# A change to a kernel

A Trainium2 kernel in raw Bass for eight cores. Each change is traced through the code before it is run; then its result is given, and at the end why.

## The inputs

From the reference program:

~~~python
D_MODEL = 2048
BATCH = 8
SEQ = 2048
DEPTH = 1
RET_HEADS = 4
RET_HEAD_DIM = 256
RET_WIDTH = RET_HEADS * RET_HEAD_DIM
RET_CHUNK = 128
RET_ROPE_THETA = 10000.0
MOBA_HEADS = 8
MOBA_HEAD_DIM = 128
MOBA_WIDTH = MOBA_HEADS * MOBA_HEAD_DIM
MOBA_BLOCK = 256
MOBA_TOPK = 3
MOBA_Q_CHUNK = 64
ROPE_THETA = 500000.0
ROT_DIM = MOBA_HEAD_DIM // 4
D_FF = 5632
CONV_WIDTH = 3
EPS = 1e-6
IN_SIZES = (RET_WIDTH, RET_WIDTH, RET_WIDTH, RET_WIDTH,
            MOBA_WIDTH, MOBA_WIDTH, MOBA_WIDTH,
            D_MODEL, D_MODEL)
IN_TOTAL = sum(IN_SIZES)
def setup_inputs(seed: int = 0) -> dict:
    key = jax.random.key(seed)
    ks = jax.random.split(key, 14)
    f32 = jnp.float32
    def normal(k, shape, scale):
        return jax.random.normal(k, shape, f32) * scale
    def gain(k, shape):
        return 1.0 + 0.05 * jax.random.normal(k, shape, f32)
    return {
        "x": jax.random.normal(ks[0], (BATCH, SEQ, D_MODEL), f32),
        "attn_norm_w": gain(ks[1], (DEPTH, D_MODEL)),
        "w_in": normal(ks[2], (DEPTH, D_MODEL, IN_TOTAL), D_MODEL ** -0.5),
        "ret_norm_w": gain(ks[3], (DEPTH, RET_WIDTH)),
        "w_ret_up": normal(ks[4], (DEPTH, RET_WIDTH, D_MODEL), RET_WIDTH ** -0.5),
        "w_moba_up": normal(ks[5], (DEPTH, MOBA_WIDTH, D_MODEL), MOBA_WIDTH ** -0.5),
        "w_out": normal(ks[6], (DEPTH, D_MODEL, D_MODEL), D_MODEL ** -0.5),
        "ffn_norm_w": gain(ks[7], (DEPTH, D_MODEL)),
        "w_ffn_up": normal(ks[8], (DEPTH, D_MODEL, 2 * D_FF), D_MODEL ** -0.5),
        "conv_w": normal(ks[9], (DEPTH, CONV_WIDTH, 2 * D_FF), CONV_WIDTH ** -0.5),
        "conv_b": normal(ks[10], (DEPTH, 2 * D_FF), 0.01),
        "w_ffn_down": normal(ks[11], (DEPTH, D_FF, D_MODEL), D_FF ** -0.5),
        "final_norm_w": gain(ks[12], (D_MODEL,)),
    }
~~~

## The kernel

This version passes the check below. Parts that the changes do not touch are left out, as marked.

~~~python
import math
from contextlib import ExitStack
import numpy as np
import ml_dtypes
import concourse.bass as bass
import concourse.mybir as mybir
from concourse.bass_utils import run_bass_kernel_spmd
F32 = mybir.dt.float32
BF16 = mybir.dt.bfloat16
AF = mybir.ActivationFunctionType
ALU = mybir.AluOpType
AX = mybir.AxisListType
S = 2048
D = 2048
NT = 16
KC = 16
# ... lines 17 to 32 left out
    def mark(self, *event):
        self.n += self.step
        self.counts[event] = self.n
        return self.sem, self.step
    def also(self, *event):
        self.counts[event] = self.n
    def at(self, *event):
        return self.sem, (self.counts[event] if self.final else 1)
class Kern:
    pass
def _consts():
    c = {}
    bf = ml_dtypes.bfloat16
    c["c_ident"] = np.eye(128, dtype=np.float32).astype(bf)
    c["c_ones"] = np.ones((128, 128), np.float32).astype(bf)
    c["c_cm"] = np.where(np.arange(128)[None, :] <= np.arange(128)[:, None], 0.0, -1e30).astype(bf)
    pos = np.arange(S, dtype=np.float64)
    inv = 500000.0 ** (-np.arange(0, 32, 2, dtype=np.float64) / 32.0)
    ang = (pos[None, :].astype(np.float32) * inv[:, None].astype(np.float32)).astype(np.float32).astype(np.float64)
    c["c_mcos"] = np.concatenate([np.cos(ang)] * 4, 0).astype(np.float32)
    c["c_msin"] = np.concatenate([-np.sin(ang), np.sin(ang)] * 2, 0).astype(np.float32)
    pastneg = np.zeros((128, 16, 8), np.float32)
    past01 = np.zeros((128, 16, 8), np.float32)
    ownneg = np.full((128, 16, 8), -1e30, np.float32)
# ... lines 57 to 68 left out
    inv_r = 10000.0 ** (-np.arange(0, 256, 2, dtype=np.float64) / 256.0)
    ang_r = (pos[None, :].astype(np.float32) * inv_r[:, None].astype(np.float32)).astype(np.float32).astype(np.float64)
    c["c_rcos"] = np.cos(ang_r).astype(np.float32)
    c["c_rsin"] = np.sin(ang_r).astype(np.float32)
    rdt = np.zeros((128, 4, 128), np.float64)
    rzeta = np.zeros((128, 4), np.float64)
    repsq = np.zeros((128, 4, 512), np.float64)
    kk_ = np.arange(128, dtype=np.float64)
    gch = np.zeros((4,), np.float64)
    for h in range(4):
        lg = np.log1p(-np.exp2(-5.0 - h))
        causal = (kk_[:, None] <= kk_[None, :])
        rdt[:, h, :] = np.where(causal, np.exp(-lg * (kk_[:, None] + 1.0)) / 16.0, 0.0)
        rzeta[:, h] = np.exp(lg * (127.0 - kk_)) / 16.0
        eq = EPS / np.exp(2.0 * lg * (kk_ + 1.0))
        repsq[:, h, :] = np.tile(eq, 4)[None, :]
        gch[h] = np.exp(lg * 128.0)
    c["c_rdt"] = rdt.astype(np.float32)
    c["c_rzeta"] = rzeta.astype(np.float32)
    c["c_repsq"] = repsq.astype(np.float32)
# ... lines 89 to 99 left out
def lay(nc, k, base, specs):
    for name, shape, dtype in specs:
        k.tile[name] = nc.alloc_sbuf_tensor_at(name, list(shape), dtype, offset=base)
# ... lines 103 to 107 left out
def place_tiles(nc, k):
    k.tile = {}
    r = lay(nc, k, 16512, [("ident", [128, 128], BF16), ("ones", [128, 128], BF16), ("epst", [128, 1], F32)])
    a = lay(nc, k, r, ring("wring", NW, [128, KC, 128], BF16))
    h = lay(nc, k, a, [("hT", [128, KC, S], BF16)])
    f = lay(nc, k, h, [("m_cos", [64, S], F32), ("m_sin", [64, S], F32), ("m_cm", [128, 128], BF16),
                       ("m_pastneg", [128, 128], F32), ("m_past01", [128, 128], F32), ("m_ownneg", [128, 128], F32)]
            + ring("m_R", 2, [64, S], F32) + [("m_P", [64, S], F32)] + ring("m_qT", 2, [128, S], BF16)
# ... lines 116 to 118 left out
    lay(nc, k, f, [("m_qT2", [128, S], BF16), ("m_kT2", [128, S], BF16), ("m_vtok2", [128, NT, 130], BF16)]
        + ring("m_E", 2, [128, S], BF16) + ring("m_ET", 3, [128, 1024], BF16) + ring("m_oq", 2, [128, NT, 128], BF16)
        + ring("m_oout", 2, [128, S], BF16) + [
        ("m_s1", [128, 128], F32), ("m_cmp", [128, 1024], BF16), ("m_rank", [128, 128], F32)]
        + ring("m_selb", 2, [128, 128], F32) + ring("m_bm", 2, [128, 8], F32) + ring("m_max", 2, [128, 1], F32)
        + ring("m_bias", 2, [128, 8], F32) + [("m_seen", [128, 8], F32), ("m_km32", [128, 8], F32)]
        + ring("m_kmb", 2, [128, 8], BF16) + ring("m_rec", 2, [128, 3], F32))
# ... lines 126 to 135 left out
    m = lay(nc, k, w, [("o_wout0", [128, KC, 512], BF16), ("o_wout1", [128, KC, 512], BF16)])
    lay(nc, k, m, [("o_mgt0", [128, 14 * 128], BF16), ("o_mgt1", [128, 14 * 128], BF16)])
    lay(nc, k, a, [("h2T", [128, KC, S], BF16)])
    lay(nc, k, h, [("o_wout2", [128, KC, 512], BF16), ("o_wout3", [128, KC, 512], BF16)]
# ... lines 140 to 154 left out
    k.psum_full = one("psum_full")
    k.act_out = one("act_out")
    k.dve_out = one("dve_out")
# ... lines 158 to 177 left out
def weight_plan(k):
    d = k.dram
    plan = []
    for h in range(8):
        for what, off in (("mq", OFF_MQ), ("mk", OFF_MK), ("mv", OFF_MV)):
            plan.append(((what, h), d["w_in"], off // 128 + h, KC))
    for h in range(4):
        for what, off in (("rq", OFF_RQ), ("rk", OFF_RK), ("rv", OFF_RV), ("rg", OFF_RG)):
            for c in range(2):
                plan.append(((what, h, c), d["w_in"], off // 128 + h * 2 + c, KC))
    for c in range(KC):
        plan.append((("gr", c), d["w_in"], OFF_GR // 128 + c, KC))
        plan.append((("gm", c), d["w_in"], OFF_GM // 128 + c, KC))
        plan.append((("ru", c), d["w_ret_up"], c, 8))
        plan.append((("mu", c), d["w_moba_up"], c, 8))
    for c in range(NFF):
        plan.append((("fa", c), d["w_ffn_up"], c, KC))
        plan.append((("fb", c), d["w_ffn_up"], NFF + c, KC))
    k.w_plan = plan
    k.w_index = {key: i for i, (key, _, _, _) in enumerate(plan)}
def moba_units():
    start = [(what, h, j) for j in range(4) for h in range(2) for what in ("mq", "mk", "mv")]
    start += [("mq", 2, j) for j in range(4)] + [("bs", 0, 0)]
    heads = []
    for h in range(8):
        own = [(what, h + 2, j) for what in ("mq", "mk", "mv") for j in range(4)] if h + 2 < 8 else []
        own = own[4:] if h == 0 else own
        if h + 1 < 8:
            own.insert(min(3, len(own)), ("bs", h + 1, 0))
        heads.append(own)
    return start, heads
START_UNITS = moba_units()[0]
HEAD_UNITS = moba_units()[1]
UNIT_AT = {u: n for n, u in enumerate(START_UNITS + [u for own in HEAD_UNITS for u in own])}
UNIT_OF = {n: u for u, n in UNIT_AT.items()}
# ... lines 213 to 224 stand in the diff
    return [sum(u % NT // 4 + 1 for u in range(g)) for g in range(NG + 1)]
CHUNK = first_chunks()
def bank_fills():
    fills = []
    for s in range(NG + 2):
        if 1 <= s <= NG:
            fills += [("E", s - 1, f) for f in range((s - 1) % NT // 8 + 1)]
        if s % NT == 10 and s < NG:
            fills.append(("O", s // NT, 0))
        if s % NT == 1 and s > NT:
            fills.append(("O", s // NT - 1, 1))
    return {x: n for n, x in enumerate(fills)}
FILL_AT = bank_fills()
E_FILL = {x: n for n, x in enumerate(x for x in FILL_AT if x[0] == "E")}
def o_fill(s):
    if s % NT == 10 and s < NG:
        return "O", s // NT, 0
    return ("O", s // NT - 1, 1) if s % NT == 1 and s > NT else None
def unit_free(engine, k, n):
    if n >= 2:
        what, h, j = UNIT_OF[n - 2]
        if what == "mv":
            engine.wait_ge(*k.act_out.at("mv", h, j))
        elif what == "bs":
            engine.wait_ge(*k.dve_out.at("m_s1", h))
        else:
            engine.wait_ge(*k.dve_out.at("m_rr", what, h, j))
def pe_weights(pe, k, *key):
    i = k.w_index[key]
    pe.wait_ge(*k.w_in[i % NW].at(*key))
    return k.tile[f"wring{i % NW}"]
def pe_norm_tile(pe, k, t):
    xn = k.tile[f"p_xn{t % 2}"]
    pe.wait_ge(*k.dve_out.at("p_xn", t))
    for half in range(2):
        bank = 2 + 2 * (t % 2) + half
        pv = k.ps[bank][:].bitcast(BF16)
        if t >= 2:
            pe.wait_ge(*(k.dve_out if half else k.act_out).at("p_hT", t - 2, half))
        for c8 in range(8):
            c = half * 8 + c8
            mm = pe.transpose(pv[:, c8 * 128:(c8 + 1) * 128], xn[:, c * 128:(c + 1) * 128], k.tile["ident"][:])
        mm.then_inc(*k.psum_full.mark("p_tr", t, half))
def pe_norm(pe, k):
    pe.wait_ge(*k.const_in.at("ident"))
    done = 0
    for s in range(20):
        if s < NT:
            pe_norm_tile(pe, k, s)
        while done < 24 and 2 * done < 3 * (s - 3):
            what, h, j = START_UNITS[done]
# ... lines 276 to 286 stand in the diff
        mm = pe.matmul(k.ps[bank][:, :], wt[:, kc, :], acts[:, kc, j * 512:(j + 1) * 512],
                       start=(kc == 0), stop=(kc == nk - 1))
    return mm
def pe_unit(pe, k, unit, part):
    what, h, j = unit
    T, n = k.tile, UNIT_AT[unit]
    bank = n % 2
    if part == 0:
        unit_free(pe, k, n)
    if what == "bs":
        pe.wait_ge(*k.dve_out.at("m_rot", h))
        pe.wait_ge(*k.dve_out.at("m_kmb", h))
        for t in range(NT):
            mm = pe.matmul(k.ps[bank][:, t * 8:(t + 1) * 8], T[f"m_qT{h % 3}"][:, t * 128:(t + 1) * 128],
                           T[f"m_kmb{h % 2}"][:, 0:8], start=True, stop=True)
        mm.then_inc(*k.psum_full.mark(*unit))
# ... lines 303 to 317 stand in the diff
def pe_moba_s(pe, k, g, c):
    T, h, t = k.tile, g // NT, g % NT
    n = CHUNK[g] + c
    bank = 2 + n % 4
    lo, hi = 512 * c, min(512 * (c + 1), 128 * (t + 1))
    if n >= 4:
        pe.wait_ge(*k.act_out.at("m_exp", n - 4))
    else:
        pe.wait_ge(*k.act_out.at("p_hT", NT - 1, 0))
        pe.wait_ge(*k.dve_out.at("p_hT", NT - 1, 1))
    if t == 0:
        pe.wait_ge(*k.dve_out.at("m_rot", h))
    last = c == t // 4
    mm = pe.matmul(k.ps[bank][:, 0:hi - lo], T[f"m_qT{h % 3}"][:, t * 128:(t + 1) * 128], T[f"m_kT{h % 3}"][:, lo:hi],
                   start=True, stop=not last)
    if last:
        mm = pe.matmul(k.ps[bank][:, hi - lo - 128:hi - lo], T["ident"][:], T["m_cm"][:], start=False, stop=True)
    mm.then_inc(*k.psum_full.mark("m_S", n))
def pe_moba_t(pe, k, g, f):
    t, e = g % NT, FILL_AT["E", g, f]
    hi = min(8 * f + 8, t + 1)
    pv = k.ps[6][:].bitcast(BF16)
    pe.wait_ge(*k.act_out.at("m_exp", CHUNK[g] + (hi - 1) // 4))
    if e >= 1:
        pe.wait_ge(*k.act_out.at("m_et", e - 1))
    for i in range(8 * f, hi):
        mm = pe.transpose(pv[:, i % 8 * 128:(i % 8 + 1) * 128], k.tile[f"m_E{g % 2}"][:, i * 128:(i + 1) * 128],
                          k.tile["ident"][:])
    mm.then_inc(*k.psum_full.mark("m_T", e))
def pe_moba_pv(pe, k, g, f):
    T, h, t = k.tile, g // NT, g % NT
    pe.wait_ge(*k.act_out.at("m_et", FILL_AT["E", g, f]))
    if f == 0:
        if t == 0:
            pe.wait_ge(*k.act_out.at("mv", h, 3))
            pe.wait_ge(*k.dve_out.at("m_vone"))
        if t % 3 == 0 and g > 0:
            pe.wait_ge(*k.dve_out.at("m_oq", g - 1))
    ef = E_FILL["E", g, f]
    o = k.ps[7][:, t % 3 * 129:t % 3 * 129 + 129]
    for i in range(8 * f, min(8 * f + 8, t + 1)):
        mm = pe.matmul(o, T[f"m_ET{ef % 3}"][:, i % 8 * 128:(i % 8 + 1) * 128], T[f"m_vtok{h % 3}"][:, i, 0:129],
                       start=(i == 0), stop=(i == t))
    mm.then_inc(*k.psum_full.mark("m_PV", ef))
    if f == t // 8:
        k.psum_full.also("m_O", g)
def pe_moba_otr(pe, k, h, half):
    e = FILL_AT["O", h, half]
    pv = k.ps[6][:].bitcast(BF16)
    pe.wait_ge(*k.dve_out.at("m_oq", h * NT + (15 if half else 8)))
    pe.wait_ge(*k.act_out.at("m_et", e - 1))
    for t8 in range(8):
        mm = pe.transpose(pv[:, t8 * 128:(t8 + 1) * 128], k.tile[f"m_oq{h % 2}"][:, half * 8 + t8, :], k.tile["ident"][:])
    mm.then_inc(*k.psum_full.mark("m_T", e))
def pe_moba(pe, k):
    pe.wait_ge(*k.moba_in.at("all"))
# ... lines 374 to 397 stand in the diff
def pe_ret_pair(pe, k, h, what, before):
    w0, w1 = pe_weights(pe, k, what, h, 0), pe_weights(pe, k, what, h, 1)
    for j in range(4):
        base = 2 * (j % 2)
        if j >= 2:
            pe.wait_ge(*(k.dve_out if what in ("rq", "rk") else k.act_out).at(what, h, j - 2))
        elif before is not None:
            pe.wait_ge(*(k.dve_out if before in ("rq", "rk") else k.act_out).at(before, h, j + 2))
        elif h >= 1:
            pe.wait_ge(*k.dve_out.at("r_or", h - 1, 3))
        pe_project(pe, k, w0, base, j, k.tile["hT"])
        pe_project(pe, k, w1, base + 1, j, k.tile["hT"]).then_inc(*k.psum_full.mark(what, h, j))
    k.psum_full.also("used", what, h, 0)
    k.psum_full.also("used", what, h, 1)
def pe_ret_tok(pe, k, h):
    T = k.tile
    for what, src in (("r_kTok", "r_kT"), ("r_vtok", "r_vT")):
        for g in range(4):
# ... lines 416 to 422 left out
            for t4 in range(4):
                for c in range(2):
                    n = t4 * 2 + c
                    t = g * 4 + t4
                    mm = pe.transpose(pv[:, n * 128:(n + 1) * 128], T[src][:, c, t * 128:(t + 1) * 128], T["ident"][:])
            mm.then_inc(*k.psum_full.mark(what, h, g))
def pe_ret_a(pe, k, h, n):
    T, st = k.tile, n % 2
# ... lines 431 to 435 left out
    for c in range(2):
        mm = pe.matmul(k.ps[st][:, 0:128], T["r_kT"][:, c, cs], T["r_qT"][:, c, cs], start=(c == 0), stop=(c == 1))
    mm.then_inc(*k.psum_full.mark("r_S", h, n))
    if n < NT - 1:
        if n >= 2:
            pe.wait_ge(*k.dve_out.at("r_W", h, n - 2))
        for c in range(2):
            mm = pe.matmul(k.ps[2 + st][:, c * 256:(c + 1) * 256], T["r_kTok"][:, n, c * 128:(c + 1) * 128],
                           T["r_vtok"][:, n, :], start=True, stop=True)
        mm.then_inc(*k.psum_full.mark("r_KV", h, n))
def pe_ret_b(pe, k, h, n):
    T, st = k.tile, n % 2
# ... lines 448 to 451 left out
    elif h >= 1:
# ... lines 453 to 455 left out
    for ec in range(2):
        reg = k.ps[4 + st][:, ec * 128:(ec + 1) * 128]
        mm = pe.matmul(reg, T["r_vtok"][:, n, ec * 128:(ec + 1) * 128], T[f"r_PT{st}"][:], start=True, stop=(n == 0))
        if n > 0:
            for c in range(2):
                mm = pe.matmul(reg, T[f"r_Wb{st}"][:, c * 256 + ec * 128:c * 256 + (ec + 1) * 128], T["r_qT"][:, c, cs],
                               start=False, stop=(c == 1))
    mm.then_inc(*k.psum_full.mark("r_O", h, n))
def pe_ret(pe, k):
    T = k.tile
    pe.wait_ge(*k.act_out.at("end", "moba"))
    pe.wait_ge(*k.dve_out.at("end", "moba"))
    for h in range(4):
# ... lines 469 to 479 left out
        for j in range(4):
# ... lines 481 to 484 left out
            for c in range(2):
                mm = pe.matmul(k.ps[j][:, :], T["ones"][:], T["r_vT"][:, c, sl], start=(c == 0), stop=(c == 1))
            mm.then_inc(*k.psum_full.mark("r_ssq", h, j))
    k.psum_full.also("end", "ret")
def pe_merge(pe, k):
    T = k.tile
# ... lines 491 to 495 left out
    for c in range(KC):
        ws = [pe_weights(pe, k, what, c) for what in ("gr", "gm", "ru", "mu")]
        for j in range(4):
# ... lines 499 to 502 left out
            gate = pe_project(pe, k, ws[0], base, j, T["hT"])
            if j == 3:
                gate.then_inc(*k.psum_full.mark("used", "gr", c))
            pe_project(pe, k, ws[1], base + 1, j, T["hT"]).then_inc(*k.psum_full.mark("g_gate", it))
# ... lines 507 to 517 left out
def pe_out_tr(pe, k, t):
    T = k.tile
    pe.wait_ge(*k.dve_out.at("o_xn", t))
    for half in range(2):
        bank = 4 + 2 * (t % 2) + half
        pv = k.ps[bank][:].bitcast(BF16)
        if t >= 2:
            pe.wait_ge(*k.act_out.at("o_h2T", t - 2, half))
        for c8 in range(8):
            c = half * 8 + c8
            mm = pe.transpose(pv[:, c8 * 128:(c8 + 1) * 128], T["o_xn"][:, c * 128:(c + 1) * 128], T["ident"][:])
        mm.then_inc(*k.psum_full.mark("o_tr", t, half))
def pe_out(pe, k):
    T = k.tile
    pe.wait_ge(*k.act_out.at("end", "merge"))
    for n, (t, cg) in enumerate(OUT_ORDER):
        bank = n % 4
        if n < 4:
            pe.wait_ge(*k.dve_out.at("g_tt", 4 * KC - 2))
# ... lines 537 to 540 left out
        if n == 0:
            pe.wait_ge(*k.dve_out.at("g_mg", 4 * (KC - 1) - 1))
        for kc in range(KC):
            if kc < 14:
                lhsT = T[f"o_mgt{t % 3}"][:, kc * 128:(kc + 1) * 128]
            else:
                lhsT = T[f"g_mgc{kc % 2}"][:, t * 128:(t + 1) * 128]
            if n == 0 and kc == 15:
                pe.wait_ge(*k.dve_out.at("end", "merge"))
            mm = pe.matmul(k.ps[bank][:, :], lhsT, T[f"o_wout{cg}"][:, kc, :], start=(kc == 0), stop=(kc == KC - 1))
        mm.then_inc(*k.psum_full.mark("o_mm", t, cg))
        if (t, cg) == (2, 3):
            pe_out_tr(pe, k, 0)
        elif t == 3 and cg == 1:
            pe_out_tr(pe, k, 1)
        elif t == 3 and cg == 3:
            pe_out_tr(pe, k, 2)
        elif t >= 4 and cg == 2:
            pe_out_tr(pe, k, t - 1)
    k.psum_full.also("end", "out")
def pe_ffn_up(pe, k):
    T = k.tile
    for c in range(NFF):
        wa, wb = pe_weights(pe, k, "fa", c), pe_weights(pe, k, "fb", c)
        for j in range(4):
            for ab, wt in enumerate((wa, wb)):
# ... lines 567 to 571 left out
                elif g < 4:
# ... lines 573 to 575 left out
                pe_project(pe, k, wt, g % 8, j, T["h2T"]).then_inc(*k.psum_full.mark("f_up", g))
# ... lines 577 to 599 left out
def pe_ffn_down(pe, k):
    T = k.tile
    for n, (half, t, q) in enumerate(DOWN):
# ... lines 603 to 611 left out
        for kc in range(NH):
            mm = pe.matmul(k.ps[n % 8][:, :], gt[:, kc * 128:(kc + 1) * 128], T[f"d_wd{w}"][:, kc, :],
                           start=(kc == 0), stop=(kc == NH - 1))
        mm.then_inc(*k.psum_full.mark("d_mm", n))
# ... lines 616 to 630 left out
def norm_evict(k, t, half):
    pv = k.ps[2 + 2 * (t % 2) + half][:].bitcast(BF16)
    out = k.tile["hT"][:, half * 8:(half + 1) * 8, t * 128:(t + 1) * 128]
    return out, pv.rearrange("p (c n) -> p c n", n=128)
def act_norm(act, k):
    T = k.tile
# ... lines 637 to 641 left out
            if s >= 1:
                act.wait_ge(*k.act_out.at("p_ss", s - 1))
            if s >= 2:
                act.wait_ge(*k.psum_full.at("p_tr", s - 2, 1))
            act_rms(act, k, "p", s, T[f"p_xt{s % 4}"], T[f"p_xn{s % 2}"])
        if 1 <= s <= NT:
            out, pv = norm_evict(k, s - 1, 0)
            act.wait_ge(*k.psum_full.at("p_tr", s - 1, 0))
            act.activation(out=out, in_=pv, func=AF.Copy).then_inc(*k.act_out.mark("p_hT", s - 1, 0))
        while done < 24 and 2 * done < 3 * (s - 4):
            act_unit(act, k, START_UNITS[done])
            done += 1
    k.act_out.also("end", "norm")
    for unit in START_UNITS[done:]:
        act_unit(act, k, unit)
def act_unit(act, k, unit):
    what, h, j = unit
    T, ps = k.tile, k.ps[UNIT_AT[unit] % 2]
    if what == "bs":
        return
    act.wait_ge(*k.psum_full.at(*unit))
    if h == 2 and j == 0 and what == "mq":
        act.wait_ge(*k.dve_out.at("end", "norm"))
        act.wait_ge(*k.psum_full.at("p_tr", NT - 1, 1))
    if what == "mv":
        if h >= 3 and j == 0:
            act.wait_ge(*k.psum_full.at("m_O", (h - 3) * NT + NT - 1))
        act.activation(out=T[f"m_vtok{h % 3}"][:, 4 * j:4 * j + 4, 0:128],
                       in_=ps[:, :].rearrange("p (t n) -> p t n", n=128), func=AF.Copy).then_inc(*k.act_out.mark(*unit))
    else:
        if h >= 3 and j == 0:
            act.wait_ge(*k.psum_full.at("m_S", CHUNK[(h - 2) * NT] - 1))
        act.activation(out=T[f"m_{what[1]}T{h % 3}"][:, j * 512:(j + 1) * 512], in_=ps[:, :], func=AF.Copy).then_inc(
# ... lines 675 to 681 stand in the diff
    act.wait_ge(*k.dve_out.at("m_bias", g))
    if g >= 2:
        act.wait_ge(*k.psum_full.at("m_T", FILL_AT["E", g - 2, (g - 2) % NT // 8]))
    for n in range(t // 2 + 1):
        c = n // 2
        bank = k.ps[2 + (CHUNK[g] + c) % 4]
        lo, hi = 256 * n, min(256 * (n + 1), 128 * (t + 1))
        a = act.activation(out=k.tile[f"m_E{g % 2}"][:, lo:hi], in_=bank[:, lo - 512 * c:hi - 512 * c], func=AF.Exp,
                           bias=k.tile[f"m_bias{g % 2}"][:, n:n + 1], scale=SCALE)
        if n % 2 == 1 or n == t // 2:
            a.then_inc(*k.act_out.mark("m_exp", CHUNK[g] + c))
def act_moba_et(act, k, g, f):
    e, ef = FILL_AT["E", g, f], E_FILL["E", g, f]
    width = (min(8 * f + 8, g % NT + 1) - 8 * f) * 128
    act.wait_ge(*k.psum_full.at("m_T", e))
    if ef >= 3:
        act.wait_ge(*k.psum_full.at("m_PV", ef - 3))
    act.activation(out=k.tile[f"m_ET{ef % 3}"][:, 0:width], in_=k.ps[6][:].bitcast(BF16)[:, 0:width],
                   func=AF.Copy).then_inc(*k.act_out.mark("m_et", e))
def act_moba_otr(act, k, h, half):
    e = FILL_AT["O", h, half]
    act.wait_ge(*k.psum_full.at("m_T", e))
    if half == 0 and h >= 2:
        act.wait_ge(*k.om_out[h % 2].at(h - 2))
    act.activation(out=k.tile[f"m_oout{h % 2}"][:, half * 1024:(half + 1) * 1024], in_=k.ps[6][:].bitcast(BF16),
                   func=AF.Copy).then_inc(*k.act_out.mark("m_et", e))
    k.act_out.also("m_oout", h, half)
def act_moba(act, k):
    for s in range(NG + 2):
# ... lines 711 to 721 stand in the diff
            act_moba_otr(act, k, *o_fill(s)[1:])
    k.act_out.also("end", "moba")
def act_ret(act, k):
    T = k.tile
    act.wait_ge(*k.psum_full.at("end", "moba"))
    act.wait_ge(*k.dve_out.at("end", "moba"))
    act.wait_ge(*k.om_out[0].at("end"))
    act.wait_ge(*k.om_out[1].at("end"))
    act.wait_ge(*k.const_in.at("ret"))
    for h in range(4):
        for what, dst, func in (("rv", "r_vT", AF.Copy), ("rg", "r_gs", AF.Silu)):
            if h >= 1 and what == "rv":
                act.wait_ge(*k.dve_out.at("r_or", h - 1, 3))
            for j in range(4):
# ... lines 736 to 759 left out
def act_merge(act, k):
    T = k.tile
# ... lines 762 to 764 left out
    for it in range(4 * KC):
# ... lines 766 to 780 left out
    T = k.tile
# ... lines 782 to 790 left out
def act_ffn_up(act, k):
    T = k.tile
    act.wait_ge(*k.psum_full.at("end", "out"))
    act.wait_ge(*k.const_in.at("ffn"))
    for c in range(NFF):
        for j in range(4):
            n = 4 * c + j
            for ab in range(2):
# ... lines 799 to 804 left out
                elif j == 0:
# ... lines 806 to 824 left out
    T = k.tile
# ... lines 826 to 843 left out
def dve_norm(dve, k):
    T = k.tile
# ... lines 846 to 854 left out
            dve_rstd(dve, k, "p", s, T[f"p_xt{s % 4}"], T["p_wbc"], T[f"p_xn{s % 2}"]).then_inc(
                *k.dve_out.mark("p_xn", s))
        if 1 <= s <= NT:
            out, pv = norm_evict(k, s - 1, 1)
            dve.wait_ge(*k.psum_full.at("p_tr", s - 1, 1))
            dve.tensor_copy(out=out, in_=pv).then_inc(*k.dve_out.mark("p_hT", s - 1, 1))
            if s == NT:
                k.dve_out.also("end", "norm")
        while done < 24 and 2 * done < 3 * (s - 4):
            dve_unit(dve, k, START_UNITS[done])
            done += 1
    for unit in START_UNITS[done:24]:
        dve_unit(dve, k, unit)
def v3(ap2d):
    return ap2d.rearrange("p (t n) -> p t n", n=8)
def dve_unit(dve, k, unit):
    what, h, j = unit
    if what == "bs":
        dve_moba_select(dve, k, h)
    elif what != "mv":
        lo = 32 * (what == "mk")
        dve.wait_ge(*k.act_out.at(*unit))
        if h >= 2 and j == 0:
            dve.wait_ge(*k.dve_out.at("m_rot", h - 2))
        dve.tensor_copy(out=k.tile[f"m_R{h % 2}"][lo:lo + 32, j * 512:(j + 1) * 512],
                        in_=k.ps[UNIT_AT[unit] % 2][0:32, :]).then_inc(*k.dve_out.mark("m_rr", what, h, j))
def dve_rotate(dve, k, h, part):
    T, R, P = k.tile, k.tile[f"m_R{h % 2}"], k.tile["m_P"]
    if part == 0:
        dve.wait_ge(*k.dve_out.at("m_rr", "mk", h, 3))
        dve.wait_ge(*k.swap_in.at(h))
        dve.tensor_tensor(out=R[:], in0=R[:], in1=T["m_cos"][:], op=ALU.mult).then_inc(*k.dve_out.mark("m_rcos", h))
    elif part == 1:
        dve.tensor_tensor(out=P[:], in0=P[:], in1=T["m_sin"][:], op=ALU.mult).then_inc(*k.dve_out.mark("m_rsin", h))
    elif part < 4:
        lo = 32 * (part - 2)
        dve.wait_ge(*k.dve_out.at("m_rsin", h))
        dve.tensor_tensor(out=T[f"m_{'qk'[part - 2]}T{h % 3}"][0:32, :], in0=R[lo:lo + 32, :], in1=P[lo:lo + 32, :],
                          op=ALU.add).then_inc(*k.dve_out.mark("m_rot", h))
    else:
        dve.wait_ge(*k.dve_out.at("m_rot", h))
        if h >= 1:
            dve.wait_ge(*k.dve_out.at("m_kmb", h - 1))
        dve.tensor_reduce(out=T["m_km32"][:, 0:8], in_=T[f"m_kT{h % 3}"][:, :].rearrange("p (n s) -> p n s", s=256),
                          axis=AX.X, op=ALU.add).then_inc(*k.dve_out.mark("m_km32", h))
        dve.wait_ge(*k.dve_out.at("m_km32", h))
        if h >= 2:
            dve.wait_ge(*k.psum_full.at("bs", h - 2, 0))
        dve.tensor_scalar(out=T[f"m_kmb{h % 2}"][:], in0=T["m_km32"][:], scalar1=1.0 / 256.0, scalar2=None,
                          op0=ALU.mult).then_inc(*k.dve_out.mark("m_kmb", h))
def dve_moba_select(dve, k, h):
    T = k.tile
    s1, cmpt, rank, selb = T["m_s1"], T["m_cmp"], T["m_rank"], T[f"m_selb{h % 2}"]
    dve.wait_ge(*k.psum_full.at("bs", h, 0))
    if h >= 1:
        dve.wait_ge(*k.dve_out.at("m_selb", h - 1))
    dve.tensor_tensor(out=s1[:], in0=k.ps[UNIT_AT["bs", h, 0] % 2][:, 0:128], in1=T["m_pastneg"][:], op=ALU.add).then_inc(
        *k.dve_out.mark("m_s1", h))
    dve.wait_ge(*k.dve_out.at("m_s1", h))
    dve.tensor_tensor(out=cmpt[:].rearrange("p (t n m) -> p t n m", n=8, m=8),
                      in0=v3(s1[:]).unsqueeze(2).to_broadcast([128, NT, 8, 8]),
                      in1=v3(s1[:]).unsqueeze(3).to_broadcast([128, NT, 8, 8]), op=ALU.is_gt).then_inc(
        *k.dve_out.mark("m_cmp", h))
    dve.wait_ge(*k.dve_out.at("m_cmp", h))
    dve.tensor_reduce(out=v3(rank[:]), in_=cmpt[:].rearrange("p (t n m) -> p t n m", n=8, m=8), axis=AX.X,
                      op=ALU.add).then_inc(*k.dve_out.mark("m_rank", h))
    dve.wait_ge(*k.dve_out.at("m_rank", h))
    dve.scalar_tensor_tensor(out=rank[:], in0=rank[:], scalar=3.0, in1=T["m_past01"][:], op0=ALU.is_lt,
                             op1=ALU.mult).then_inc(*k.dve_out.mark("m_best", h))
    dve.wait_ge(*k.dve_out.at("m_best", h))
    if h >= 2:
        dve.wait_ge(*k.dve_out.at("m_bias", (h - 1) * NT - 1))
    dve.scalar_tensor_tensor(out=selb[:], in0=rank[:], scalar=1e30, in1=T["m_ownneg"][:], op0=ALU.mult,
                             op1=ALU.add).then_inc(*k.dve_out.mark("m_selb", h))
def dve_moba_max(dve, k, g):
    T, h, t = k.tile, g // NT, g % NT
# ... lines 931 to 935 left out
    for c in range(t // 4 + 1):
        bank = k.ps[2 + (CHUNK[g] + c) % 4]
# ... lines 938 to 940 left out
        if whole:
            dve.tensor_reduce(out=bm[:, 2 * c:2 * c + whole],
                              in_=bank[:, 0:256 * whole].rearrange("p (n s) -> p n s", s=256), axis=AX.X,
                              op=ALU.max).then_inc(*k.dve_out.mark("m_bm", g, 2 * c))
        if width % 256:
            dve.tensor_reduce(out=bm[:, 2 * c + whole:2 * c + whole + 1], in_=bank[:, 256 * whole:width], axis=AX.X,
# ... lines 947 to 953 left out
    dve.tensor_tensor(out=T["m_seen"][:, 0:nb], in0=bm[:, 0:nb], in1=selb, op=ALU.add).then_inc(
# ... lines 955 to 963 left out
def dve_moba_norm(dve, k, g):
    T, h, t = k.tile, g // NT, g % NT
# ... lines 966 to 971 left out
    dve.reciprocal(rec[:, 0:n], o[:, :, 128]).then_inc(*k.dve_out.mark("m_rec", g))
    dve.wait_ge(*k.dve_out.at("m_rec", g))
    if h >= 2 and t == 2:
        dve.wait_ge(*k.psum_full.at("m_T", FILL_AT["O", h - 2, 1]))
    dve.tensor_tensor(out=T[f"m_oq{h % 2}"][:, t + 1 - n:t + 1, :], in0=o[:, :, 0:128],
                      in1=rec[:, 0:n].unsqueeze(2).to_broadcast([128, n, 128]), op=ALU.mult).then_inc(
        *k.dve_out.mark("m_oq", g))
def dve_moba(dve, k):
    T = k.tile
    dve.wait_ge(*k.moba_in.at("all"))
    dve.wait_ge(*k.act_out.at("end", "norm"))
    dve.wait_ge(*k.psum_full.at("p_tr", NT - 1, 1))
    dve.memset(T["m_vtok2"][:, :, 128:130], 1.0).then_inc(*k.dve_out.mark("m_vone"))
    for part in range(5):
        dve_rotate(dve, k, 0, part)
    for unit in START_UNITS[24:]:
        dve_unit(dve, k, unit)
    parts = [(1, part) for part in range(5)]
    for s in range(NG + 2):
        g = s - 2
        if g >= 0 and (g % NT % 3 == 2 or g % NT == 15):
            dve_moba_norm(dve, k, g)
        if s < NG:
# ... lines 995 to 1002 stand in the diff
    k.dve_out.also("end", "moba")
def dve_ret_rot(dve, k, h, what, dst, before):
    T = k.tile
    tm = [T[f"r_tmp{i}"] for i in range(4)]
    for j in range(4):
        sl = slice(j * 512, (j + 1) * 512)
        a, b = k.ps[2 * (j % 2)], k.ps[2 * (j % 2) + 1]
        dve.wait_ge(*k.psum_full.at(what, h, j))
        if j > 0:
            dve.wait_ge(*k.dve_out.at(what + "_rot", h, j - 1))
        elif before is not None:
            dve.wait_ge(*k.dve_out.at(*before))
        dve.tensor_tensor(out=tm[0][:], in0=a[:, :], in1=T["r_cos"][:, sl], op=ALU.mult)
        dve.tensor_tensor(out=tm[1][:], in0=b[:, :], in1=T["r_sin"][:, sl], op=ALU.mult)
        dve.tensor_tensor(out=tm[2][:], in0=b[:, :], in1=T["r_cos"][:, sl], op=ALU.mult)
        dve.tensor_tensor(out=tm[3][:], in0=a[:, :], in1=T["r_sin"][:, sl], op=ALU.mult).then_inc(
            *k.dve_out.mark(what, h, j))
        dve.wait_ge(*k.dve_out.at(what, h, j))
        dve.tensor_tensor(out=dst[:, 0, sl], in0=tm[0][:], in1=tm[1][:], op=ALU.subtract)
        dve.tensor_tensor(out=dst[:, 1, sl], in0=tm[2][:], in1=tm[3][:], op=ALU.add).then_inc(
            *k.dve_out.mark(what + "_rot", h, j))
    k.dve_out.also(what, h, 3)
def dve_ret(dve, k):
    T = k.tile
# ... lines 1027 to 1031 left out
    _, gch = _get_consts()
    for h in range(4):
# ... lines 1034 to 1042 left out
        for n in range(NT + 1):
            if n < NT:
# ... lines 1045 to 1048 left out
                elif h >= 1:
# ... lines 1050 to 1053 left out
            if 0 <= m < NT - 1:
# ... lines 1055 to 1058 left out
                elif h >= 1:
# ... lines 1060 to 1062 left out
                else:
                    dve.scalar_tensor_tensor(out=T["r_W"][:], in0=T["r_W"][:], scalar=float(gch[h]),
                                             in1=k.ps[2 + st][:, :], op0=ALU.mult, op1=ALU.add).then_inc(
                        *k.dve_out.mark("r_W", h, m))
        dve.wait_ge(*k.act_out.at("r_sq", h))
        for j in range(4):
# ... lines 1069 to 1072 left out
            dve.scalar_tensor_tensor(out=T["r_nrm"][:], in0=k.ps[j][:, :], scalar=1.0 / 256.0, in1=T["r_epsq"][:, h, :],
                                     op0=ALU.mult, op1=ALU.add).then_inc(*k.dve_out.mark("r_ms", h, j))
# ... lines 1075 to 1087 left out
def dve_merge(dve, k):
    T = k.tile
# ... lines 1090 to 1092 left out
    for c in range(KC):
        mc = T[f"g_mgc{c % 2}"]
        for j in range(4):
# ... lines 1096 to 1106 left out
            dve.tensor_tensor(out=mc[:, j * 512:(j + 1) * 512], in0=T[f"g_sg{k2}"][:], in1=T[f"g_sg{k2 + 1}"][:],
                              op=ALU.add).then_inc(*k.dve_out.mark("g_mg", it))
    k.dve_out.also("end", "merge")
def dve_out_stage(dve, k):
    T = k.tile
    for n, (t, cg) in enumerate(OUT_ORDER):
# ... lines 1113 to 1116 left out
        dve.tensor_tensor(out=xb[:, cs], in0=k.ps[n % 4][:, :], in1=xb[:, cs], op=ALU.add).then_inc(
# ... lines 1118 to 1124 left out
def dve_ffn_up(dve, k):
    T = k.tile
# ... lines 1127 to 1134 left out
    for c in range(NFF):
        for j in range(4):
            n = 4 * c + j
            for ab in range(2):
# ... lines 1139 to 1141 left out
                for tap in (1, 0):
                    if tap == 0:
                        dve.wait_ge(*k.dve_out.at("f_tap", c, j, ab, 1))
                    dve.scalar_tensor_tensor(out=y[:], in0=u[:, j * 512 + tap:j * 512 + tap + 512],
                                             scalar=T["f_convw"][:, tap * 88 + chn:tap * 88 + chn + 1], in1=y[:],
                                             op0=ALU.mult, op1=ALU.add).then_inc(
# ... lines 1148 to 1153 left out
    T, c, j = k.tile, n // 4, n % 4
# ... lines 1155 to 1160 left out
def dve_ffn_down(dve, k):
    T = k.tile
    for n, (half, t, q) in enumerate(DOWN):
# ... lines 1164 to 1168 left out
        dve.tensor_tensor(out=xr[:, cs], in0=k.ps[n % 8][:, :], in1=xr[:, cs], op=ALU.add).then_inc(
# ... lines 1170 to 1198 left out
def pool_program(pool, k):
    first_merge = 8 * 3 + 4 * 8
    n_attn = first_merge + KC * 4
# ... lines 1202 to 1222 left out
    for q in (2, 3):
        for kc in range(0, NH, 2):
            pool_wd(pool, k, 0, q, kc, kc + 2)
    for q in (0, 1):
        for kc in range(0, NH, 2):
            pool.wait_ge(*k.psum_full.at("d_mm", 10 + q * NH + kc))
            pool_wd(pool, k, 1, q, kc, kc + 2)
    for q in (2, 3):
        pool.wait_ge(*k.psum_full.at("d_mm", DOWN_LAST["w", 0, q - 2]))
        for kc in range(0, NH, 2):
            pool_wd(pool, k, 1, q, kc, kc + 2)
# ... lines 1234 to 1236 left out
def sp_norm(sp, k):
# ... lines 1238 to 1250 left out
    for tile, src in (("m_cos", d["c_mcos"]), ("m_sin", d["c_msin"]), ("m_cm", d["c_cm"]),
                      ("m_pastneg", d["c_pastneg"].rearrange(flat)), ("m_past01", d["c_past01"].rearrange(flat)),
                      ("m_ownneg", d["c_ownneg"].rearrange(flat))):
        sp.dma_start(out=k.tile[tile][:], in_=src).then_inc(*k.moba_in.mark("all"))
def sp_moba(sp, k):
    T = k.tile
    def swap(h):
        if h >= 1:
            sp.wait_ge(*k.dve_out.at("m_rot", h - 1))
        for lo, what in ((0, "mq"), (32, "mk")):
# ... lines 1261 to 1272 left out
    T, d = k.tile, k.dram
# ... lines 1274 to 1286 left out
def sp_merge(sp, k):
    T = k.tile
# ... lines 1289 to 1295 left out
    for c in range(KC - 2):
# ... lines 1297 to 1299 left out
    sp.wait_ge(*k.mg_out[0].at(KC - 4))
    sp.wait_ge(*k.mg_out[1].at(KC - 3))
def sp_out(sp, k):
    T, d = k.tile, k.dram
# ... lines 1304 to 1330 left out
    T, d = k.tile, k.dram
# ... lines 1332 to 1351 left out
    T, d = k.tile, k.dram
# ... lines 1353 to 1393 left out
def build_nc(book):
    consts, _ = _get_consts()
# ... lines 1396 to 1398 left out
    def din(name, shape, dt=F32):
        k.dram[name] = nc.dram_tensor(name, list(shape), dt, kind="ExternalInput").ap()
    din("x", [S, D])
    din("w_in", [IN_TOTAL // 128, 128, KC, 128])
    din("w_ret_up", [KC, 128, 8, 128])
    din("w_moba_up", [KC, 128, 8, 128])
    din("w_out", [4, 128, KC, 512])
    din("w_ffn_up", [2 * NFF, 128, KC, 128])
# ... lines 1407 to 1415 left out
    inputs = list(k.dram)
    k.dram["out"] = nc.dram_tensor("out", [S, D], F32, kind="ExternalOutput").ap()
    def scratch(name, shape, dt):
        return nc.dram_tensor(name, list(shape), dt, kind="Internal").ap()
    k.om = scratch("scr_om", [1024, S], BF16)
    k.oret = scratch("scr_or", [1024, S], BF16)
    k.mg = scratch("scr_mg", [NT, 128, KC * 128], BF16)
# ... lines 1423 to 1426 left out
    with ExitStack() as stack:
        k.ps = [stack.enter_context(nc.psum_tensor(f"ps{i}", [128, 512], F32)) for i in range(8)]
# ... lines 1429 to 1441 left out
def _shared_inputs(inputs):
    consts, _ = _get_consts()
    f = lambda a: np.ascontiguousarray(np.asarray(a, dtype=np.float32))
    def tiled(w, n):
        rows, cols = w.shape
        return f(np.asarray(w).reshape(rows // 128, 128, cols // n, n).transpose(2, 1, 0, 3))
    m = {
# ... lines 1449 to 1457 left out
        "retw_t": f(np.asarray(inputs["ret_norm_w"][0]).reshape(8, 128).T),
        "convw_t": f(np.asarray(inputs["conv_w"][0]).reshape(3, 88, 128).transpose(2, 0, 1).reshape(128, 264)),
        "convb_t": f(np.asarray(inputs["conv_b"][0]).reshape(88, 128).T),
# ... lines 1461 to 1463 left out
def kernel(**inputs):
    nc, names = build()
    shared = _shared_inputs(inputs)
    xs = np.asarray(inputs["x"], dtype=np.float32)
    in_maps = []
    for b in range(8):
        mm = dict(shared)
        mm["x"] = np.ascontiguousarray(xs[b])
        in_maps.append({k: mm[k] for k in names})
    res = run_bass_kernel_spmd(nc, in_maps, core_ids=list(range(8)))
    return np.stack([np.asarray(r["out"], dtype=np.float32) for r in res.results], axis=0)
~~~

## The check

Each version is built for the chip and then run in the instruction-level simulator with its race detector on. The run must end, and the outputs must be finite and agree with the reference within bounds. A version can fail by a data race, a semaphore race, a deadlock, NaN or inf, wrong values, a read of memory that it has not written, or a refusal by the build. The simulator fills memory that was never written with NaN and refuses most reads of bytes that still belong to an earlier tile. The race detector takes semaphore waits and drains, with what follows from them, as order. Queue order serves between TensorE's matmuls and transposes, except in the row-tile case below; on another engine it does not order a compute instruction's write after an earlier compute instruction's read, whatever the distance. It also counts as data races, when nothing orders them, two engines on one PSUM bank and 32-partition quadrant, reads included; two matmuls from different row tiles of one tiling mode into one bank and quadrant; and two Pool instructions in which different Q7 cores both read or both write the same 16 partitions, the cores being counted from each operand's start partition. A wait on an engine's compute instruction covers its earlier compute instructions. Most reads of SBUF or PSUM bytes last written under another tensor's name are refused, padding included.

## Change 1, to the kernel above

~~~diff
--- before.py
+++ after.py
@@ -213,12 +213,16 @@
 def fill_plan():
     plan = []
     for own in HEAD_UNITS:
-        parts = [(u, p) for u in own for p in range(1 if u[0] == "bs" else 4)]
-        share = np.cumsum([1.1 + 0.22 * (t + 1) for t in range(NT) for _ in range(3)])
-        ends = [round(len(parts) * float(s / share[-1])) for s in share]
+        parts = [(u, p) for u in own for p in range(1 if u[0] == "bs" else 8)]
+        slots = []
+        for t in range(NT):
+            shares = [1.5 * (c <= t // 4) for c in range(4)] + [2.0, 1.5 if t > 8 or t == 0 else 0.7]
+            slots += [(1.1 + 0.22 * (t + 1)) * w / sum(shares) for w in shares]
+        share = np.cumsum(slots)
+        ends = [round(len(parts) * float(w / share[-1])) for w in share]
         begins = [0] + ends[:-1]
-        plan += [[parts[begins[3 * t + i]:ends[3 * t + i]] for i in range(3)] for t in range(NT)]
-    return plan + [[[], [], []], [[], [], []]]
+        plan += [[parts[begins[6 * t + i]:ends[6 * t + i]] for i in range(6)] for t in range(NT)]
+    return plan + [[[] for _ in range(6)] for _ in range(2)]
 FILL = fill_plan()
 NG = 8 * NT
 def first_chunks():
@@ -276,11 +280,11 @@
             if done % 6 == 0:
                 pe.wait_ge(*k.act_out.at("p_hT", 4 * j + 3, 0))
                 pe.wait_ge(*k.dve_out.at("p_hT", 4 * j + 3, 1))
-            for part in range(4):
+            for part in range(8):
                 pe_unit(pe, k, START_UNITS[done], part)
             done += 1
     for unit in START_UNITS[24:]:
-        for part in range(1 if unit[0] == "bs" else 4):
+        for part in range(1 if unit[0] == "bs" else 8):
             pe_unit(pe, k, unit, part)
 def pe_project(pe, k, wt, bank, j, acts, nk=KC):
     for kc in range(nk):
@@ -303,15 +307,15 @@
         return
     wt = pe_weights(pe, k, what, h)
     if what == "mv":
-        t = 4 * j + part
-        for kc in range(KC):
-            mm = pe.matmul(k.ps[bank][:, part * 128:(part + 1) * 128], T["hT"][:, kc, t * 128:(t + 1) * 128], wt[:, kc, :],
+        t = 4 * j + part // 2
+        for kc in range(part % 2 * 8, part % 2 * 8 + 8):
+            mm = pe.matmul(k.ps[bank][:, part // 2 * 128:(part // 2 + 1) * 128], T["hT"][:, kc, t * 128:(t + 1) * 128], wt[:, kc, :],
                            start=(kc == 0), stop=(kc == KC - 1))
     else:
-        for kc in range(4 * part, 4 * part + 4):
+        for kc in range(2 * part, 2 * part + 2):
             mm = pe.matmul(k.ps[bank][:, :], wt[:, kc, :], T["hT"][:, kc, j * 512:(j + 1) * 512],
                            start=(kc == 0), stop=(kc == KC - 1))
-    if part == 3:
+    if part == 7:
         mm.then_inc(*k.psum_full.mark(*unit))
         if j == 3:
             k.psum_full.also("used", what, h)
@@ -374,24 +378,23 @@
     for s in range(NG + 2):
         chunks = CHUNK[s + 1] - CHUNK[s] if s < NG else 0
         fills = (s - 1) % NT // 8 + 1 if 1 <= s <= NG else 0
-        for c in range(min(chunks, 2)):
-            pe_moba_s(pe, k, s, c)
+        for c in range(4):
+            if c < chunks:
+                pe_moba_s(pe, k, s, c)
+            for unit, part in FILL[s][c]:
+                pe_unit(pe, k, unit, part)
         if fills:
             pe_moba_t(pe, k, s - 1, 0)
-        for unit, part in FILL[s][0]:
+        for unit, part in FILL[s][4]:
             pe_unit(pe, k, unit, part)
-        for c in range(2, chunks):
-            pe_moba_s(pe, k, s, c)
         if fills:
             pe_moba_pv(pe, k, s - 1, 0)
         if fills == 2:
             pe_moba_t(pe, k, s - 1, 1)
-        for unit, part in FILL[s][1]:
+        for unit, part in FILL[s][5]:
             pe_unit(pe, k, unit, part)
         if fills == 2:
             pe_moba_pv(pe, k, s - 1, 1)
-        for unit, part in FILL[s][2]:
-            pe_unit(pe, k, unit, part)
         if o_fill(s):
             pe_moba_otr(pe, k, *o_fill(s)[1:])
     k.psum_full.also("end", "moba")
@@ -675,7 +678,7 @@
             *k.act_out.mark(*unit))
 def act_units(act, k, parts):
     for unit, part in parts:
-        if part == 3:
+        if part == 7:
             act_unit(act, k, unit)
 def act_moba_exp(act, k, g):
     t = g % NT
@@ -711,11 +714,10 @@
         fills = (s - 1) % NT // 8 + 1 if 1 <= s <= NG else 0
         if fills:
             act_moba_et(act, k, s - 1, 0)
-        act_units(act, k, FILL[s][0])
+        act_units(act, k, sum(FILL[s][0:5], []))
         if fills == 2:
             act_moba_et(act, k, s - 1, 1)
-        act_units(act, k, FILL[s][1])
-        act_units(act, k, FILL[s][2])
+        act_units(act, k, FILL[s][5])
         if s < NG:
             act_moba_exp(act, k, s)
         if o_fill(s):
@@ -995,8 +997,8 @@
             dve_moba_max(dve, k, s)
         if parts:
             dve_rotate(dve, k, *parts.pop(0))
-        for unit, part in FILL[s][0] + FILL[s][1] + FILL[s][2]:
-            if part == 3 or unit[0] == "bs":
+        for unit, part in sum(FILL[s], []):
+            if part == 7 or unit[0] == "bs":
                 dve_unit(dve, k, unit)
                 if unit[0] == "mk" and unit[2] == 3:
                     parts += [(unit[1], part) for part in range(5)]
~~~

### Trace

1. Hunks in order.
 - `fill_plan`: 8 parts per projection unit instead of 4, six slots per step instead of three, with weighted shares.
 - `pe_norm`: START units loop over 8 parts.
 - `pe_unit`: `mv` covers half of KC per part and the others two kc; the increment is at `part == 7`. Banks 0 and 1.
 - `pe_moba`: each score chunk (banks 2 to 5) is followed by `FILL[s][c]`, and all four such slots come ahead of `pe_moba_t(s - 1, 0)` (bank 6).
 - `act_units`: triggers at part 7.
 - `act_moba`: slots 0 to 4 after `act_moba_et(s-1, 0)`, slot 5 after the second one.
 - `dve_moba`: walks all slots and triggers at part 7.

2. Split of a unit. For `mv`, part 0 is t=4j, kc 0..7; part 1 is kc 8..15; part 7 is t=4j+3, kc 8..15, so `stop` falls at kc=15. Each 128-column group opens with `start=(kc == 0)` after the preceding group of that bank has closed. The Trainium skill's PSUM page says that `first_mm` clears bits over the bank and not data, so the finished columns survive. For `mq`, part 7 covers kc 14 and 15. Between the parts other matmuls go to banks 2 to 7 only, and the next unit uses the other bank. Sums are complete at the increment.

3. START units. All 8 parts run in both loops, `bs` once. `act_unit` and `dve_unit` are called there per unit without a part test. The counts agree.

4. Score chunks moved earlier. `pe_moba_s` waits `k.act_out.at("m_exp", n - 4)`. With n=CHUNK[s]+c and c at most 3, n-4 is below CHUNK[s], so it belongs to step s-1 or earlier. ACT issues `act_moba_exp` for step s-1 before anything of step s. Moving chunks 2 and 3 ahead of the transposes introduces no circular need by itself.

5. Fill slots moved earlier. At part 0, `unit_free(pe, k, n)` makes PE wait for the evacuation of unit n-2. For `mq` and `mk` that is `engine.wait_ge(*k.dve_out.at("m_rr", what, h, j))`. The increment comes from `dve_unit`, which itself waits `k.act_out.at(*unit)`. ACT issues that unit in the step where its part 7 sits, after `act_moba_et(act, k, s - 1, 0)`, whose first wait is `k.psum_full.at("m_T", e)`. That count is marked by `pe_moba_t(pe, k, s - 1, 0)`, now after slots 0 to 3. Question: can part 7 of unit n-2 and part 0 of unit n both fall in slots 0 to 3 of one step? Unit n-1 lies between them. With 8 parts there this takes ten consecutive parts; but a `bs` unit has one part, so three consecutive parts suffice.

6. Plan for head 0. `own` after `own[4:]` is mk0..mk3, mv0..mv3 of head 2, with ("bs",1,0) inserted at 3: mk0, mk1, mk2, bs, mk3, and so on. Parts: 8*8+1 = 65. mk2 part 7 is index 23, bs is 24, mk3 part 0 is 25.
 The shares total 17.6 + 0.22*136 = 47.52. The cumulative share before t=8 is 8.8 + 0.22*36 = 16.72, times 65/47.52 = 22.87, which rounds to 23.
 Step t=8 has share 1.1+0.22*9 = 3.08. The weights are 1.5, 1.5, 1.5, 0, 2.0, 0.7, sum 7.2, so slots 0 to 2 get 0.6417 each.
 Ends: 17.362 gives 23.75, 24; 18.003 gives 24.63, 25; 18.645 gives 25.503, 26.
 Hence slot 0 = [mk2 part 7], slot 1 = [bs], slot 2 = [mk3 part 0]. All three precede `pe_moba_t(7, 0)`.

7. The last rounding has a margin of only 0.003, so head 1 is formed too. `own` has 12 units plus bs, 97 parts: mq2 part 7 is index 23, bs 24, mq3 part 0 is 25. Cumulative before t=6: 6.6+4.62 = 11.22, times 97/47.52 = 22.90, 23. The step share is 2.64, weights 1.5, 1.5, 0, 0, 2.0, 0.7, sum 5.7, so slots 0 and 1 get 0.6947. Ends: 11.915 gives 24.32, 24; 12.609 gives 25.74, 26. Slot 0 = [mq2 part 7], slot 1 = [bs, mq3 part 0]. The same pattern, with a wide margin; heads 1 to 5 repeat it.

8. Engines at s=8.
 - PE issues S chunk 0, mk2 part 7, S chunk 1, bs, S chunk 2, then reaches mk3 part 0 and waits for `m_rr` of (mk,2,2).
 - ACT has finished exp of step 7 and enters step 8. `fills = (s - 1) % NT // 8 + 1` is 7//8+1 = 1, so `act_moba_et(7, 0)` comes first and waits for `m_T` of (E,7,0).
 - DVE completes `dve_moba_max(8)` at most, then stands in `dve_unit` on `act_out` of (mk,2,2).
 - `pe_moba_t(7, 0)` stands behind mk3 part 0 on PE.
 The cycle is PE on DVE, DVE on ACT, ACT on PE. Queue order on each engine cannot pass a waiting instruction: the Trainium skill's TensorE page allows only an LDWEIGHTS pull-ahead, with MATMULs in program order, and ACT and DVE are strict FIFO.

9. Could a wait be satisfied by a count reached another way? `at` returns the cumulative count of its event once `final`. `m_T` for (E,7,0) lies above everything PE has incremented, because its mark follows mk3 part 0 in program order. `m_rr` for mk2 is DVE's own next increment for that unit. Neither can arrive early.

10. Did the old order escape? There FILL[s][0] came after `pe_moba_t(s - 1, 0)`, so ACT's copy could go ahead and reach mk2. The removed ordering was the support.

11. Other places. bs(1) at s=8 waits `m_kmb` of head 1, whose five rotation parts are popped in DVE steps 0 to 4, so that closes. The final two steps hold six empty lists each, and `sum(FILL[s], [])` is empty. The `m_E` and `m_ET` rings keep their waits.

12. Weighing. No unordered access appears in the printed lines before the stall. The cycle is met at step 8 of head 0 and, independently of the close rounding, at t=6 of head 1; it holds on every schedule because all three engine orders are fixed. The forecast is a deadlock.

Verdict before the run: it deadlocks (chance of passing: 3 in 100).

### Result

The version deadlocked.

~~~text
DeadlockException: Deadlock detected!
simulate(): machine quiescent with 5 timeline(s) still parked — deadlock:
  Core 0: DVE waits for ACT, ACT waits for PE, PE waits for DVE.
  Core 0: DVE is stuck at I-30758 (EventSemaphore, just before kernel.py:881): act_out (Sem101) is 97 and must be >= 99. ACT I-25915 (Activation, kernel.py:702) would add 1, but comes 2 instructions after I-25913, where ACT is stuck; 1806 more instructions would add to it.
  Core 0: ACT is stuck at I-25913 (EventSemaphore, just before kernel.py:702): psum_full (Sem100) is 94 and must be >= 95. PE I-1828 (Matmult, kernel.py:348) would add 1, but comes 13 instructions after I-1815, where PE is stuck; 1797 more instructions would add to it.
  Core 0: PE is stuck at I-1815 (EventSemaphore, just before kernel.py:316): dve_out (Sem102) is 139 and must be >= 140. DVE I-30759 (TensorCopy, kernel.py:881) would add 1, but comes 1 instruction after I-30758, where DVE is stuck; 2462 more instructions would add to it.
  Core 0: SP is stuck at I-37561 (EventSemaphore, just before kernel.py:1264): dve_out (Sem102) is 139 and must be >= 161. DVE I-30759 (TensorCopy, kernel.py:881) would add 1, but comes 1 instruction after I-30758, where DVE is stuck; 2462 more instructions would add to it.
  Core 0: PL is stuck at I-36980 (EventSemaphore, just before kernel.py:1192): psum_full (Sem100) is 94 and must be >= 106. PE I-1828 (Matmult, kernel.py:348) would add 1, but comes 13 instructions after I-1815, where PE is stuck; 1797 more instructions would add to it.
~~~

## Trying a fix

Step 8 found this cycle: PE's I-1815 is mk3's `unit_free` (139 of 140), DVE's I-30758 awaits mk2's copy (97 of 99), and ACT's I-25913 awaits `m_T` (94 of 95). ACT must take slots 0 to 3 before `act_moba_et(act, k, s - 1, 0)`, matching PE's order.

~~~diff
--- before.py
+++ after.py
@@ -713,7 +713,8 @@
     for s in range(NG + 2):
         fills = (s - 1) % NT // 8 + 1 if 1 <= s <= NG else 0
+        act_units(act, k, sum(FILL[s][0:4], []))
         if fills:
             act_moba_et(act, k, s - 1, 0)
-        act_units(act, k, sum(FILL[s][0:5], []))
+        act_units(act, k, FILL[s][4])
         if fills == 2:
             act_moba_et(act, k, s - 1, 1)
~~~

ACT now copies mk2 before it needs `m_T`, so DVE can mark `m_rr` and PE can pass mk3. The new risk is DVE's `dve_moba_max` needing a score chunk behind the PE wait. At t=8 the wait follows chunk 2, and at t=6 chunk 1, each the last. Copies keep their own waits, so no new race is expected; left-out waits are the remaining doubt. Chance of passing: 91 in 100.

The patched version passed the check.

The run confirms that the reordered ACT stream gets past the stall and that no second fault shows; it was not run on a chip. The patch cures the fault and keeps the eight parts and all the early fill slots. The `m_ET` copy now stands behind filler copies, whose parts PE issues ahead of those transposes anyway. Slots 4 and 5 already stood in matching order, so no other printed place needs mending.

## Why change 1 failed

The rule is that the waits between streams which run in order must not close a cycle with those orders: if PE needs an evacuation before it can issue a transpose, ACT may not wait for that transpose ahead of the evacuation. The one-part unit bs makes two banks too few to hide this. Before the change, every filler slot followed `pe_moba_t(pe, k, s - 1, 0)` on PE.

A chip would hang too (not run): the Trainium skill's page on debugging hangs names an unsatisfiable set of semaphore waits as a usual cause.

The trace in hindsight. Steps 5, 6 and 8 decided it, and they hold. The recount agrees: 65 parts, 22.87, then 23.75, 24.63 and 25.503, rounding to 24, 25 and 26; for head 1, 22.90, 24.32 and 25.74.

The message confirms step 8: 32 `p_tr`, 29 start units, 12 score chunks, 7 `m_T`, 7 `m_PV` and 2 filler units make 89, and three chunks, mk2 and bs of step 8 make 94. The thirteen instructions to I-1828 also fit a weight wait, two matmuls, two waits and eight transposes.

The result settles the narrow rounding in step 7. The head 1 cycle was never reached by the failing run. The patched version ran past both places and passed, which fits the reading that ACT's order closed the cycle. No deciding step rested on left-out lines.

To carry over. When filler work is moved ahead of an instruction that another in-order engine waits on first, count whether a unit's last part and the first part of the unit two places later can both land before it, and count one-part units as they are. If they can, the evacuating engine must reach the evacuation before it waits for that instruction; giving it the same order does this.
